# A change to a kernel

A Trainium2 kernel in raw Bass. Each change is traced through the code before it is run; then its result is given, and at the end why.

## The inputs

From the reference program:

~~~python
D_MODEL = 1024
BATCH = 1
SEQ = 512
DEPTH = 2
HEAD_DIM = 64
BLOCK = 128
EPS = 1e-6
NEG = -1e30
A_HEADS = 8
A_KV_HEADS = 2
IDX_HEADS = 8
IDX_DIM = 64
TOPK_MAX = 256
LRU_WIDTH = 512
LRU_BLOCKS = 8
CONV_WIDTH = 4
LRU_C = 8.0
C_HEADS = 8
Q_LORA = 256
KV_LORA = 128
QK_NOPE = 64
QK_ROPE = 32
V_DIM = 64
ROPE_THETA = 10000.0
D_HEADS = 8
D_KV_HEADS = 2
WINDOW = 128
N_BRANCH = 4
BRANCH_WIDTH = 512
N_ALIBI = A_HEADS + D_HEADS
D_FF = 2816
IN_SPLITS = (A_HEADS * HEAD_DIM, A_KV_HEADS * HEAD_DIM, A_KV_HEADS * HEAD_DIM,
             IDX_HEADS * IDX_DIM, IDX_DIM, IDX_HEADS,
             LRU_WIDTH, LRU_WIDTH,
             Q_LORA, KV_LORA + QK_ROPE,
             D_HEADS * HEAD_DIM, D_KV_HEADS * HEAD_DIM, D_KV_HEADS * HEAD_DIM,
             N_BRANCH * D_MODEL)
IN_WIDTH = sum(IN_SPLITS)
kernel_name = "hybrid_gated_dsa_rglru_mla_swa_macaron"
gather_rows = jax.vmap(lambda rows, idx: rows[idx])
~~~

The reference program's inputs, by name, type and shape:

~~~text
x: float32 [1, 512, 1024]
c: float32 [1, 1024]
w_ada: float32 [2, 1024, 9216]
b_ada: float32 [2, 9216]
norm_g: float32 [2, 6, 1024]
ffn1_w_in: float32 [2, 1024, 5632]
ffn1_w_out: float32 [2, 2816, 1024]
w_in: float32 [2, 1024, 7656]
conv_w: float32 [2, 4, 512]
conv_b: float32 [2, 512]
lru_wa: float32 [2, 8, 64, 64]
lru_ba: float32 [2, 512]
lru_wx: float32 [2, 8, 64, 64]
lru_bx: float32 [2, 512]
lru_lambda: float32 [2, 512]
mla_g_q: float32 [2, 256]
mla_g_kv: float32 [2, 128]
mla_w_uq: float32 [2, 256, 768]
mla_w_ukv: float32 [2, 128, 1024]
swa_sinks: float32 [2, 8]
w_branch: float32 [2, 4, 512, 1024]
w_out: float32 [2, 1024, 1024]
ffn2_w_in: float32 [2, 1024, 5632]
ffn2_w_out: float32 [2, 2816, 1024]
~~~

## The kernel

This version passes the check below. Parts that the changes do not touch are left out, as marked.

~~~python
from contextlib import ExitStack
import numpy as np
import concourse.bass as bass
from concourse import mybir
F32 = mybir.dt.float32
F32R = mybir.dt.float32r
ALU = mybir.AluOpType
ACT = mybir.ActivationFunctionType
AX_X = mybir.AxisListType.X
P = 128
DEPTH, D, T, FF = 2, 1024, 512, 2816
KD = D // P
TB = T // P
FT = FF // P
HEADS, HD = 8, 64
NOPE, ROPE = 64, 32
# ... lines 17 to 21 left out
C_SCALE = (NOPE + ROPE) ** -0.5
# ... lines 23 to 26 left out
RING, LEAD = 4, 3
# ... lines 28 to 37 left out
VTOK_BANK = {"D": 7, "A": 3}
# ... lines 39 to 43 left out
S_SLOTS, PT_SLOTS = 4, 3
PARTS = 4
def mixer_schedule():
    def quarters(units):
        for it in units:
# ... lines 49 to 68 left out
    def merge(n):
        for mp in range(KD // 2):
            yield ("gate", n, 2 * mp)
# ... lines 72 to 79 stand in the diff
        if n % 3 == 2:
            yield fill.pop(0)
    rounds = [("topk", b, r) for b in range(1, TB) for r in range(TOPK // 8)]
# ... lines 83 to 110 left out
MIXER = list(mixer_schedule())
# ... lines 112 to 118 left out
U_BANK = {it: c for c, it in enumerate(it for it in MIXER if it[0] in ("in", "gate"))}
# ... lines 120 to 124 left out
        _d += 2
V_USES = _d
FFN_UNITS = 2 * FT + FT
# ... lines 128 to 134 stand in the diff
ADA_GROUPS = KD
PE_ROWS = 2
ADA_ROWS = [[[], [0], [1], [2]], [[3], [4], [5, 6], [7]]]
ADA_LOADS = [[[], [0, 1], [2], [3]], [[4], [5], [6], [7]]]
C_IN = 32
def ada_chunks(l, f):
    return ADA_FFN[f] - (2 if f == 1 and l == DEPTH - 1 else 0)
# ... lines 142 to 144 left out
    def __init__(self, sem, per_layer, start=0):
        self.sem, self.per_layer, self.start = sem, per_layer, start
    def at(self, l, n):
        return l * self.per_layer + (self.start + n)
def trunk_kernel(nc, stream, ada, ada0, pars, par0, cvec, ccol, consts, mixc, lruw, x_in, out):
    with ExitStack() as ctx:
        base = 16512
        marks = {}
        def at(name, shape, dt, where):
            return nc.alloc_sbuf_tensor_at(name, shape, dt, offset=base + where)
        K = 1024
# ... lines 156 to 161 left out
        M0 = 96 * K
# ... lines 163 to 185 left out
        yH = [at(f"y_high{i}", [P, 4, T], F32R, M0 + 16 * K * i) for i in range(2)]
        yL = [at(f"y_low{i}", [P, 4, T], F32R, M0 + 16 * K * i + 8 * K) for i in range(2)]
        qN = at("q_nope", [P, HEADS // 2, T], F32, M0 + 16 * K)
        qR = at("q_rope", [P, HEADS // 4, T], F32, M0 + 24 * K)
# ... lines 190 to 195 stand in the diff
        mixcs = at("mixer_consts", [P, 4 * T + 2 * P], F32, M0 + 48 * K)
        dist, causal, rope_cos, rope_sin = (mixcs[:, i * T:(i + 1) * T] for i in range(4))
        window = mixcs[:, 4 * T:4 * T + 2 * P]
        S0 = M0 + 57 * K
# ... lines 200 to 205 left out
        V0 = M0 + 69 * K
        mL = at("merged_low", [P, KD, T], F32R, V0)
        iq = at("iq", [P, 4, T], F32, V0)
# ... lines 209 to 215 stand in the diff
        av = at("av", [P, T], F32, V0 + 17 * K)
        dq = at("dq", [P, 4, T], F32, V0)
        dk = at("dk", [P, T], F32, M0 + 54 * K)
        dv = at("dv", [P, T], F32, M0 + 52 * K)
# ... lines 220 to 251 left out
        wi = tiny("wi", TB * 8)
# ... lines 253 to 259 left out
        sxe, msx, rsx = wi[:, 28:28 + TB], rsum[:, 0:TB], rsum[:, TB:2 * TB]
        nsink = parv[:, PAR["sink"]:PAR["sink"] + HEADS]
        lruv4 = tiny("lru_vectors", 4 * LRU_T)
        hba, hbx, sp4, nsp4 = (lruv4[:, LRU_T * i:LRU_T * (i + 1)] for i in range(4))
        lt = [skt[:, LRU_T * i:LRU_T * (i + 1)] for i in range(4)]
        assert base + C0 + marks["at"] <= nc.sbuf_usable_end, base + C0 + marks["at"] - nc.sbuf_usable_end
# ... lines 266 to 276 stand in the diff
        silu_col_ready = sig("silu_col_ready", 0)
        start_sq = sig("start_squares", 0)
# ... lines 279 to 299 left out
        ffn_lo = sig("ffn_lo", 2 * FT, 2)
# ... lines 301 to 327 left out
        lru_in = sig("lru_w_in", 16)
        u_evicted = sig("u_evicted", len(U_BANK), 2)
# ... lines 330 to 336 stand in the diff
        wi_psum = sig("wi_psum", 1)
        wi_ready = sig("wi_ready", 1)
        NI = HEADS * (TB - 1)
        dots_ready = sig("dots_ready", NI)
# ... lines 341 to 370 left out
        sp_exp = sig("softplus_exp", 1)
        sp_in = sig("softplus_in", 1)
# ... lines 373 to 398 stand in the diff
            eng.matmul(o, a, rhs_l, start=False, stop=False)
            return eng.matmul(o, b, rhs_h, start=False, stop=last)
        def token_product(eng, o, slot, kt, lhs_h, lhs_l, first, last):
            a, b = wH[:, slot, kt * T:(kt + 1) * T], wL[:, slot, kt * T:(kt + 1) * T]
            eng.matmul(o, lhs_h, a, start=first, stop=False)
            eng.matmul(o, lhs_l, a, start=False, stop=False)
            return eng.matmul(o, lhs_h, b, start=False, stop=last)
# ... lines 406 to 408 left out
        def wait_y(eng, l, n, tb, u_last):
            if tb < TB - 1:
                eng.wait_ge(y_done.sem, y_done.at(l, (TB - 1) * n + tb + 1))
            else:
                wait_unit(eng, l, u_last)
        block = ctx.enter_context(nc.Block())
        @block.sync
        def _(sp):
            sp.dma_start(c_row[:, :], cvec.partition_broadcast(P)).then_inc(consts_in.sem, 16)
            sp.dma_start(parv[:, 0:3 * KD], par0).then_inc(consts_in.sem, 16)
            sp.dma_start(skt[:, 0:KD], ccol).then_inc(consts_in.sem, 16)
            sp.dma_start(ident[:, :], consts[:, 0:P]).then_inc(consts_in.sem, 16)
            for tb in range(TB):
                sp.dma_start(x[:, tb], x_in[:, tb]).then_inc(x_loaded[tb].sem, 16)
            for g in range(KD):
                sp.dma_start(ada_start[:, 2 * g:2 * g + 2], ada0[:, 2 * g:2 * g + 2]).then_inc(ada_start_in[g].sem, 16)
                if g == 0:
                    for u in range(LEAD):
                        sp.dma_start(raw[:, u], stream[u]).then_inc(raw_full[u].sem, 16)
            sp.dma_start(raw[:, LEAD], stream[LEAD]).then_inc(raw_full[LEAD].sem, 16)
# ... lines 429 to 438 stand in the diff
                sp.wait_ge(ada_used.sem, ada_used.at(l, n + s - 1))
                sp.dma_start(ada_raw[:, s % 2], src.rearrange("a b p n -> p (a b n)")).then_inc(
                    ada_full[s % 2].sem, 16)
            sp.wait_ge(silu_ready.sem, 1)
            sp.dma_start(silu_dram, silu_start[0:1, :]).then_inc(silu_saved.sem, 16)
            sp.wait_ge(silu_saved.sem, 16)
            def save_gain(l, n):
                sp.wait_ge(gain_vec.sem, gain_vec.at(l, n + 1))
                sp.dma_start(gain_dram.rearrange("a (k p) -> p (a k)", p=P), vecC[:, :],
                             allow_slow_non_contiguous=True).then_inc(gain_saved.sem, 16)
# ... lines 449 to 454 stand in the diff
            def load_chunk(l, f, i, opened=0):
                c = i + (ADA_OUT + 1) * f
                for half in range(2):
                    for j in range(4):
                        if half or j >= opened:
                            load_unit(l, U_FFN[f] + j + RING, 2 * i + half)
                        for s in ADA_LOADS[half][j]:
                            load_ada(s, ada[bass.ds(l * NADA + c, 1), s:s + 1], l, 8 * c)
            for l in range(DEPTH):
                for f in range(2):
# ... lines 465 to 475 left out
                    for v in range(FT):
# ... lines 477 to 479 left out
                        if v == LEAD + 1:
                            save_gain(l, 2 * f)
                        if v == LEAD + 3:
                            load_gain(l, 2 * f)
                    if f == 0:
                        wait_unit(sp, l, U_FFN[0] + FFN_UNITS - 1)
# ... lines 486 to 491 stand in the diff
                                load_gain(l, 1)
                            if it == ("in", "rg", 0):
                                sp.wait_ge(pv_done.sem, pv_done.at(l, NS // 2))
                                sp.dma_start(lru_w[:, :, :], lruw[bass.ds(l, 1)].rearrange("a p t n -> p (a t) n")
                                             ).then_inc(lru_in.sem, 16)
            for i in range(2 * TB):
                tb, half = i // 2, slice(T * (i % 2), T * (i % 2) + T)
                sp.wait_ge(x_ready.sem, x_ready.at(DEPTH - 1, 2 * TB * 2 + i + 1))
                sp.dma_start(out[:, tb, half], x[:, tb, half]).then_inc(stored.sem, 16)
            sp.wait_ge(stored.sem, 16 * 2 * TB)
# ... lines 502 to 555 left out
        def bank_of(it):
            return bank[{"ckv": 2, "misc": 3}.get(it[1], U_BANK[it] % 2)]
        def evict(s, l, it, dst, scale=1.0):
            wait_unit(s, l, U_OF[it])
            s.activation(dst, bank_of(it)[:, :], ACT.Copy, scale=scale).then_inc(u_evicted.sem, 1)
        def merged_high(s, l, m0):
            for m in (m0, m0 + 1):
                s.wait_ge(merged_ready.sem, merged_ready.at(l, m + 1))
                s.activation(mH[:, m], merged[:, m], ACT.Copy).then_inc(mhi_ready.sem, 1)
# ... lines 565 to 569 left out
        def scalar_mixer(s, l, split_high, squares_0):
            for it in MIXER:
# ... lines 572 to 575 left out
                if kind == "in":
                    name, j = it[1], it[2]
                    if name == "cq":
                        evict(s, l, it, latent[:, j])
                        if j == 1:
                            split_high(s, l, U_OF[it] + LEAD)
                    elif name == "ckv":
                        evict(s, l, it, latent[:, 2])
                    elif name == "misc":
                        for i in range(CN):
                            s.wait_ge(u_evicted.sem, u_evicted.at(l, i + 1))
# ... lines 587 to 597 stand in the diff
                        evict(s, l, it, ak[:, :])
                    elif name == "av":
                        evict(s, l, it, av[:, :])
                    elif name == "dq":
                        evict(s, l, it, dq[:, j], -A_SCALE)
                    elif name == "dk":
                        s.wait_ge(qr_evicted.sem, qr_evicted.at(l, HEADS // 4))
                        s.wait_ge(kr_ready.sem, kr_ready.at(l, 1))
# ... lines 606 to 617 left out
                elif kind == "gate":
# ... lines 619 to 626 left out
                    wait_unit(s, l, U_OF[it])
                    s.activation(gate_t[:, m % 2], bank[U_BANK[it] % 2][:, :], ACT.Tanh, scale=0.5
                                 ).then_inc(u_evicted.sem, 1)
                elif kind == "branch" and it[1] == "B" and it[2] > 0:
                    merged_high(s, l, 2 * it[2] - 2)
                elif kind == "cnorm":
                    for j in range(CN):
                        s.wait_ge(u_ready.sem, u_ready.at(l, j + 1))
# ... lines 635 to 643 stand in the diff
                            s.wait_ge(kv_done.sem, kv_done.at(l, t + 1))
                        else:
                            wait_unit(s, l, U_OF[it])
                        src = bank[4 + t % 4]
                        if t < HEADS // 2:
                            s.activation(kN[:, t], src[:, :], ACT.Copy).then_inc(kv_evicted.sem, 1)
                        else:
                            s.activation(vC[:, t - HEADS // 2], src[:, :], ACT.Copy).then_inc(kv_evicted.sem, 1)
                elif kind == "index":
                    b, h = it[1], it[2]
                    n = HEADS * (b - 1) + h
                    s.wait_ge(dots_ready.sem, dots_ready.at(l, n + 1))
# ... lines 656 to 665 left out
                elif kind == "att":
                    st = it[1]
                    blk = y_block(st)
                    if blk is not None:
                        s.wait_ge(pv_done.sem, pv_done.at(l, HEADS * (blk + 1) // 2))
                        cols = slice(blk % TB * P, (blk % TB + 1) * P)
# ... lines 672 to 860 left out
        def vector_mixer(v, l, diagonal, normalise, gain_build, gains_0):
            for it in MIXER:
# ... lines 863 to 875 left out
                elif kind == "cbcast":
                    v.wait_ge(rs_ready.sem, rs_ready.at(l, 1))
                    diagonal(diag2[:, 0], 0)
                    v.drain()
                    diagonal(diag2[:, 1], TB).then_inc(diag2_ready.sem, 1)
# ... lines 881 to 912 stand in the diff
                    n = HEADS * (b - 1) + h
                    w = P * (b + 1)
# ... lines 915 to 921 left out
                    else:
                        v.scalar_tensor_tensor(pick[b][:, :], relu_sb[:, n % 2, 0:w], wi[:, c:c + 1], pick[b][:, :],
                                               ALU.mult, ALU.add).then_inc(index_added.sem, 1)
# ... lines 925 to 939 left out
                elif kind == "branch":
                    n, mp = it[1], it[2]
                    wait_unit(v, l, U_OF[it])
                    for m in (2 * mp, 2 * mp + 1):
                        gate = gate_t[:, m % 2]
                        v.wait_ge(u_evicted.sem, u_evicted.at(l, U_BANK[("gate", n, m)] + 1))
# ... lines 946 to 1292 left out
        def out_stage(pe, l, n, u0, units, lhs_h, lhs_l, k_ready, banks_1):
            half = units // 2
            def step(q, kt, tb):
                a, j = q // half, q % half
                k = 2 * j + kt
                cols = slice(tb * P, (tb + 1) * P)
                return token_product(pe, bank[4 - 4 * a + tb][:, :], (u0 + q) % RING, kt, lhs_h[:, k, cols],
                                     lhs_l[:, k, cols], k == 0, k == units - 1)
            for q in range(units - RING):
                if q == half:
                    banks_1()
                slot = unit_ready(pe, l, u0 + q)
                for kt in range(2):
                    if q < half:
                        k_ready(2 * q + kt)
                    for tb in range(TB):
                        mm = step(q, kt, tb)
                mm.then_inc(unit_done[slot].sem, 1)
            if units == 2 * RING:
                banks_1()
            for tb in range(TB):
                for q in range(units - RING, units):
                    slot = unit_ready(pe, l, u0 + q)
                    for kt in range(2):
                        mm = step(q, kt, tb)
                    if tb == TB - 1:
                        mm.then_inc(unit_done[slot].sem, 1)
                if tb < TB - 1:
                    mm.then_inc(y_done.sem, 1)
        def opening(pe, l, n, units):
            def h_block(tb):
                pe.wait_ge(diag_ready.sem, diag_ready.at(l, TB * n + tb + 1))
                for j in range(KD):
                    at = 2 * P * (j % 2) + P * (tb % 2)
                    mm = pe.matmul(bank[4 + j // 2][:, at:at + P], x[:, tb, j * P:(j + 1) * P], diag[:, tb],
                                   start=True, stop=True)
                    if tb % 2 and j % 2:
                        mm.then_inc(tr_ready.sem, 1)
            def products(pair, k):
                cols = slice(2 * P * pair, 2 * P * (pair + 1))
                pe.wait_ge(h_ready.sem, h_ready.at(l, h_at(n) + KD * pair + k + 1))
                for j, slot in enumerate(slots):
                    mm = product(pe, bank[j][:, cols], slot, k * P, slice(0, P), hH[:, k, cols], hL[:, k, cols], k == 0,
                                 k == KD - 1)
                    if pair == 1 and k == KD - 1:
                        mm.then_inc(unit_done[slot].sem, 1)
# ... lines 1339 to 1351 left out
        def first_opening(pe):
# ... lines 1353 to 1363 left out
            def x_tile(j):
                if j >= 4:
                    pe.wait_ge(start_hu.sem, j - 3)
                for tb in range(TB):
                    mm = pe.transpose(bank[4 + j % 4][:, tb * P:(tb + 1) * P], x_start[:, tb, j * P:(j + 1) * P],
                                      ident[:, :])
                mm.then_inc(start_tr.sem, 1)
# ... lines 1371 to 1379 left out
            for k in range(KD):
# ... lines 1381 to 1387 left out
                for j, slot in enumerate(slots):
                    mm = product(pe, bank[j][:, :], slot, k * P, slice(0, P), hH[:, k], hL[:, k], k == 0, k == KD - 1)
                    if k == KD - 1:
                        mm.then_inc(unit_done[slot].sem, 1)
                if PE_ROWS - 1 <= k < KD - 2:
                    fill(1, 3)
        def tensor_mixer(pe, l):
            opening(pe, l, 0, [U_OF[it] for it in MIXER[:LEAD]])
            for it in MIXER[LEAD:]:
                if it[0] == "part":
                    part, it = it[2], it[1]
                    steps = range(part * KD // PARTS, (part + 1) * KD // PARTS)
                else:
                    steps = range((PARTS - 1) * KD // PARTS if it in PARTED else 0, KD)
                first, last = steps[0] == 0, steps[-1] == KD - 1
                kind = it[0]
                if kind in ("in", "gate"):
                    slot = U_OF[it] % RING
                    c = U_BANK[it]
                    if first:
                        unit_ready(pe, l, U_OF[it])
                        if it[1] != "misc":
                            pe.wait_ge(u_evicted.sem, u_evicted.at(l, c - 1))
                    for k in steps:
                        mm = product(pe, bank_of(it)[:, :], slot, k * P, slice(0, P), hH[:, k], hL[:, k], k == 0,
                                     k == KD - 1)
                    if last:
                        mm.then_inc(unit_done[slot].sem, 1)
                elif kind == "cstats":
                    for j in range(CN):
                        col = 8 if j == 2 else 0
                        pe.wait_ge(sq_ready.sem, sq_ready.at(l, j + 1))
                        for tb in range(TB):
                            mm = pe.matmul(bank[7][:, col + tb:col + tb + 1], latent_sq[j][:, tb * P:(tb + 1) * P],
                                           ones[:, 0:1], start=j == 0 and tb == 0, stop=True, skip_group_check=True)
                        mm.then_inc(sq_used.sem, 1)
                elif kind == "cbcast":
                    pe.wait_ge(diag2_ready.sem, diag2_ready.at(l, 1))
                    for i in range(2):
                        mm = pe.matmul(bank[5 + i][:, :], ones[:, :], diag2[:, i].rearrange("p t n -> p (t n)"),
                                       start=True, stop=True)
                    mm.then_inc(bc_ready.sem, 1)
                elif kind == "uq":
# ... lines 1431 to 1452 stand in the diff
                        if t < HEADS // 2:
                            mm = product(pe, o[:, :], slot, P * t, slice(0, P), yH[0][:, 2], yL[0][:, 2],
                                         True, True)
                        else:
                            tb = slice((t - HEADS // 2) * P, (t - HEADS // 2 + 1) * P)
# ... lines 1458 to 1460 left out
                            mm = pe.matmul(o[:, :], yH[0][:, 2, tb], vl, start=False, stop=True)
                        mm.then_inc(kv_done.sem if t < 7 else unit_done[slot].sem, 1)
                elif kind == "wi":
                    pe.wait_ge(u_evicted.sem, u_evicted.at(l, U_BANK[("in", "misc", 0)] + 1))
                    for tb in range(TB):
                        mm = pe.transpose(bank[3][:, tb * P:(tb + 1) * P], misc[:, tb * P:(tb + 1) * P], ident[:, :])
                    mm.then_inc(wi_psum.sem, 1)
                elif kind == "index":
# ... lines 1469 to 1475 stand in the diff
                        pe.wait_ge(wi_ready.sem, wi_ready.at(l, 1))
                    if n >= 4 and n % 2 == 0:
                        pe.wait_ge(relu_ready.sem, relu_ready.at(l, n - 2))
# ... lines 1479 to 1485 stand in the diff
                    pe.wait_ge(u_evicted.sem, u_evicted.at(l, U_BANK[("in", {"A": "av", "D": "dv"}[br], 0)] + 1))
                    pe.wait_ge(u_evicted.sem, u_evicted.at(l, U_BANK[("in", "ckv", 0)] + 1))
                    if br == "A":
                        pe.wait_ge(shifted.sem, shifted.at(l, STEPS))
                    for tb in range(TB):
                        mm = pe.transpose(bank[VTOK_BANK[br]][:, tb * P:(tb + 1) * P], src[:, tb * P:(tb + 1) * P], ident[:, :])
                    mm.then_inc(vt_psum.sem, 1)
# ... lines 1493 to 1495 left out
                    latent_scores(pe, l, it[1])
                elif kind == "pv":
                    tensor_values(pe, l, it[1])
                elif kind == "branch":
                    n, mp = it[1], it[2]
                    slot = U_OF[it] % RING
                    if first:
                        unit_ready(pe, l, U_OF[it])
                    i = Y_OF[n]
                    if mp == 0 and first:
                        if n == "B":
# ... lines 1507 to 1511 left out
                    for step in steps:
# ... lines 1513 to 1516 left out
                        mm = product(pe, bank[2 + use % 2][:, :], slot, step * P, slice(0, P), yH[i][:, k], yL[i][:, k],
                                     k == 0, k == 3)
                    if last:
                        mm.then_inc(unit_done[slot].sem, 1)
# ... lines 1521 to 1530 left out
                elif kind == "out" and it[1] == 0:
# ... lines 1532 to 1535 left out
                    def banks_1():
                        pe.wait_ge(v_evicted.sem, v_evicted.at(l, V_USES))
                        pe.wait_ge(u_evicted.sem, u_evicted.at(l, len(U_BANK)))
# ... lines 1539 to 1541 left out
        def latent_scores(pe, l, g):
# ... lines 1543 to 1547 left out
            for i in range(4):
                rows = slice(64 * (i % 2), 64 * (i % 2) + 64)
                pe.matmul(score_bank(g + i)[:, 0:P * nk], qN[rows, (h + i) // 2, q], kN[rows, (h + i) // 2, kk],
                          start=True, stop=False)
            for i in range(4):
                rows = slice(32 * i, 32 * i + 32)
                pe.matmul(score_bank(g + i)[:, 0:P * nk], qR[rows, h // 4, q], kR[rows, kk], start=False,
                          stop=True).then_inc(scores_ready.sem, 1)
        def tensor_attention(pe, l, st):
            if st < NS:
                g = st
                br, b, h, k0, nk = keys(g)
# ... lines 1560 to 1565 stand in the diff
                    pe.wait_ge(u_evicted.sem, u_evicted.at(l, U_BANK[("in", "ak", 0)] + 1))
                q = slice(b * P, (b + 1) * P)
                kk = slice(k0 * P, (k0 + nk) * P)
                if br != "C" and g % 2 == 0:
                    pe.wait_ge(shifted.sem, shifted.at(l, g))
                    qq, kx = (aq, ak) if br == "A" else (dq, dk)
                    for i in range(2):
                        rows = slice(64 * i, 64 * i + 64)
                        pe.matmul(bank[4 + (g + i) % 2][:, 0:P * nk], qq[rows, h, q], kx[rows, kk], start=True,
                                  stop=True).then_inc(scores_ready.sem, 1)
            if TR_LAG <= st < NS + TR_LAG:
# ... lines 1577 to 1581 left out
                for i in range(nk):
                    mm = pe.transpose(bank[6][:, i * P:(i + 1) * P], s_sb[:, g % S_SLOTS, i * P:(i + 1) * P],
                                      ident[:, :])
                mm.then_inc(pt_ready.sem, 1)
        def tensor_values(pe, l, st):
# ... lines 1587 to 1589 left out
            if pair == 0 and g > 1:
                pe.wait_ge(ylo_ready.sem, ylo_ready.at(l, g // HEADS))
            if g % STEPS == 1:
                pe.wait_ge(vt_ready.sem, vt_ready.at(l, max(1, g // STEPS)))
            for i in range(keys(g)[4]):
                for e in range(2):
# ... lines 1596 to 1598 left out
                    mm = pe.matmul(bank[7][HD * e:HD * e + HD, pair * P:(pair + 1) * P], vv,
                                   pt_sb[(g - 1 + e) % PT_SLOTS][:, i * P:(i + 1) * P], start=i == 0,
                                   stop=i == nk - 1)
            mm.then_inc(pv_done.sem, 1)
        @block.tensor
        def _(pe):
# ... lines 1605 to 1609 left out
            for l in range(DEPTH):
                for f in range(2):
                    u0 = U_FFN[f]
                    def turn(i, units=range(4)):
                        for j in units:
# ... lines 1615 to 1617 left out
                            for k in range(KD):
                                mm = product(pe, bank[j][:, :], slot, k * P, slice(0, P), hH[:, k], hL[:, k], k == 0,
                                             k == KD - 1)
                            mm.then_inc(unit_done[slot].sem, 1)
# ... lines 1622 to 1640 left out
def _mixer_units(w_in, w_uq, w_ukv, w_branch, w_out):
    splits = {}
    at = 0
    for name, n in (("a_q", 512), ("a_k", 128), ("a_v", 128), ("i_q", 512), ("i_k", 64), ("i_w", 8), ("r_x", 512),
                    ("r_g", 512), ("c_q", 256), ("c_kv", 160), ("d_q", 512), ("d_k", 128), ("d_v", 128),
                    ("gates", 4096)):
# ... lines 1647 to 1661 stand in the diff
               "rx": "r_x", "rg": "r_g"}[name]]
        return o + P * j + r(P)
    branch_at = {n: i for i, n in enumerate("ABCD")}
    out = []
    for it in MIX_UNITS:
# ... lines 1667 to 1670 left out
        elif it[0] == "out":
            half, j = it[1] // (KD // 2), it[1] % (KD // 2)
            out.append(w_out.reshape(KD // 2, 2, P, 2, D // 2)[j, :, :, half].transpose(1, 0, 2).reshape(1, P, -1))
        elif it[0] == "branch":
            w = w_branch[branch_at[it[1]]]
            if it[1] in "AD":
                w = w[np.concatenate([pairs(0, j) for j in range(4)])]
            out.append(np.concatenate([_tile(w, P * (2 * it[2] + m) + r(P)) for m in range(2)], axis=2))
# ... lines 1679 to 1686 stand in the diff
                                          np.concatenate([P * h + 64 + r(64) for h in range(HEADS)])]))
    return out
def _feature_major(a):
    return np.ascontiguousarray(a).reshape(-1, P).T
def _constants():
    q = np.arange(P)[:, None]
# ... lines 1693 to 1697 left out
    half = ROPE // 2
# ... lines 1699 to 1701 left out
    rope_cos = np.tile(np.concatenate([cos, cos]), (4, 1))
    rope_sin = np.tile(np.concatenate([-sin, sin]), (4, 1))
    mixc = np.concatenate([dist, causal, rope_cos, rope_sin, window], axis=1)
    return np.concatenate([np.eye(P), np.ones((P, P))], axis=1).astype(np.float32), mixc.astype(np.float32)
def kernel(**inputs):
# ... lines 1707 to 1747 left out
    args = [nc.dram_tensor(k, v.shape, F32, kind="ExternalInput").ap() for k, v in arrays.items()]
    args.append(nc.dram_tensor("out", (P, TB, D), F32, kind="ExternalOutput").ap())
# ... lines 1750 to 1753 left out
~~~

## The check

Each version is built for the chip and then run in the instruction-level simulator with its race detector on. The run must end, and the outputs must be finite and agree with the reference within bounds. A version can fail by a data race, a semaphore race, a deadlock, NaN or inf, wrong values, a read of memory that it has not written, or a refusal by the build. The simulator fills memory that was never written with NaN and refuses most reads of bytes that still belong to an earlier tile. The race detector takes semaphore waits and drains, with what follows from them, as order. Queue order serves between TensorE's matmuls and transposes, except in the row-tile case below; on another engine it does not order a compute instruction's write after an earlier compute instruction's read, whatever the distance. It also counts as data races, when nothing orders them, two engines on one PSUM bank and 32-partition quadrant, reads included; two matmuls from different row tiles of one tiling mode into one bank and quadrant; and two Pool instructions in which different Q7 cores both read or both write the same 16 partitions, the cores being counted from each operand's start partition. A wait on an engine's compute instruction covers its earlier compute instructions. Most reads of SBUF or PSUM bytes last written under another tensor's name are refused, padding included.

## Change 1, to the kernel above

~~~diff
--- before.py
+++ after.py
@@ -72,8 +72,8 @@
             yield ("gate", n, 2 * mp + 1)
             yield ("branch", n, mp)
     yield from [("in", "cq", 0), ("in", "cq", 1), ("in", "ckv", 0), ("in", "misc", 0), ("cstats",), ("in", "iq", 0),
-                ("cbcast",), ("in", "iq", 1), ("cnorm",), ("in", "iq", 2), ("uq", 0), ("in", "iq", 3), ("uq", 1),
-                ("in", "ik", 0), ("krope",), ("ukv",), ("wi",)]
+                ("cbcast",), ("in", "iq", 1), ("cnorm",), ("in", "iq", 2), ("uq", 0), ("krope",), ("in", "iq", 3),
+                ("qrope", 0), ("uq", 1), ("ukv",), ("qrope", 1), ("wi",)]
     fill = list(quarters([("in", "dk", 0), ("in", "dv", 0)]))
     for n in range(HEADS * (TB - 1)):
         yield ("index", n // HEADS + 1, n % HEADS)
@@ -128,7 +128,6 @@
 U_FFN = (0, FFN_UNITS + len(MIX_UNITS))
 U_MIX = FFN_UNITS
 UNITS = 2 * FFN_UNITS + len(MIX_UNITS)
-assert UNITS % RING == 0
 U_OF = {it: U_MIX + i for i, it in enumerate(MIX_UNITS)}
 ADA_FFN = (5, 3)
 ADA_OUT = ADA_FFN[0]
@@ -190,6 +189,8 @@
         kR = at("k_rope", [P, T], F32, M0 + 28 * K)
         kN = at("k_nope", [P, HEADS // 2, T], F32, M0 + 40 * K)
         vC = at("v_mla", [P, TB, T], F32, X0)
+        q_raw = at("q_rope_raw", [P, T], F32, M0 + 30 * K)
+        q_swap = at("q_rope_swapped", [P, T], F32, M0 + 38 * K)
         latent = at("latent", [P, 3, T], F32, M0 + 32 * K)
         merged = at("merged", [P, KD, T], F32, M0 + 32 * K)
         mH = at("merged_high", [P, KD, T], F32R, M0)
@@ -209,7 +210,7 @@
         ik = at("ik", [P, T], F32, V0 + 8 * K)
         pick = {b: at(f"pick{b}", [P, P * (b + 1)], F32, V0 + 10 * K + 64 + 4 * P * [0, 0, 2, 5][b]) for b in range(1, TB)}
         misc = at("misc", [P, T], F32, V0 + 15 * K)
-        rope_tmp = at("rope_tmp", [P, T], F32, V0 + 17 * K)
+        k_swap = at("k_rope_swapped", [P, T], F32, V0 + 17 * K)
         aq = at("aq", [P, 4, T], F32, Z0)
         ak = at("ak", [P, T], F32, V0 + 8 * K + 64)
         v_tok = {"D": at("v_tok_d", [P, TB, P], F32, V0 + 15 * K), "A": at("v_tok_a", [P, TB, P], F32, M0 + 52 * K)}
@@ -266,11 +267,10 @@
         bank = [ctx.enter_context(nc.psum_tensor(f"bank{i}", [P, T], F32)) for i in range(8)]
         def sig(name, per_layer, start=0):
             return Signal(ctx.enter_context(nc.semaphore(name)), per_layer, start)
-        per_slot = UNITS // RING
-        raw_full = [sig(f"raw_full{i}", 16 * per_slot) for i in range(RING)]
-        hi_ready = [sig(f"hi_ready{i}", per_slot) for i in range(RING)]
-        lo_ready = [sig(f"lo_ready{i}", per_slot, 1) for i in range(RING)]
-        unit_done = [sig(f"unit_done{i}", per_slot, 1) for i in range(RING)]
+        raw_full = [sig(f"raw_full{i}", 0) for i in range(RING)]
+        hi_ready = [sig(f"hi_ready{i}", 0) for i in range(RING)]
+        lo_ready = [sig(f"lo_ready{i}", 0, 1) for i in range(RING)]
+        unit_done = [sig(f"unit_done{i}", 0, 1) for i in range(RING)]
         consts_in = sig("consts_in", 0)
         x_loaded = [sig(f"x_loaded{i}", 0) for i in range(TB)]
         late_in = sig("late_consts_in", 0)
@@ -330,7 +330,10 @@
         v_evicted = sig("v_evicted", V_USES, 2)
         qn_evicted = sig("q_nope_evicted", HEADS // 2)
         qr_evicted = sig("q_rope_evicted", HEADS // 4)
-        uq_done = sig("uq_done", HEADS - 2)
+        uq_done = sig("uq_done", 4)
+        q_raw_ready = sig("q_rope_raw_ready", 2)
+        q_swapped = sig("q_rope_swapped", 2 * 16 * 8)
+        k_swapped = sig("k_rope_swapped", 16 * 2)
         kv_done = sig("kv_done", 7)
         kv_evicted = sig("kv_evicted", 8)
         kr_ready = sig("k_rope_ready", 1)
@@ -373,26 +376,24 @@
         lru_params = sig("lru_params", 1)
         stored = sig("stored", 0)
         def use_of(l, u):
-            if u >= UNITS:
-                l, u = l + 1, u - UNITS
-            return l, u % RING, u // RING
+            return (l * UNITS + u) % RING, (l * UNITS + u) // RING
         def split_high(eng, l, u, i=0):
-            l, slot, n = use_of(l, u)
-            eng.wait_ge(raw_full[slot].sem, raw_full[slot].at(l, 16 * (n + i + 1)))
-            eng.wait_ge(unit_done[slot].sem, unit_done[slot].at(l, n + i))
+            slot, n = use_of(l, u)
+            eng.wait_ge(raw_full[slot].sem, raw_full[slot].at(0, 16 * (n + i + 1)))
+            eng.wait_ge(unit_done[slot].sem, unit_done[slot].at(0, n + i))
             eng.activation(wH[:, slot], raw[:, slot], ACT.Copy).then_inc(hi_ready[slot].sem, 1)
         def split_low(eng, l, u, i=0):
-            l, slot, n = use_of(l, u)
-            eng.wait_ge(hi_ready[slot].sem, hi_ready[slot].at(l, n + i + 1))
+            slot, n = use_of(l, u)
+            eng.wait_ge(hi_ready[slot].sem, hi_ready[slot].at(0, n + i + 1))
             eng.tensor_tensor(wL[:, slot], raw[:, slot], wH[:, slot].bitcast(F32), ALU.subtract
                               ).then_inc(lo_ready[slot].sem, 1)
         def unit_ready(eng, l, u, i=0):
-            l, slot, n = use_of(l, u)
-            eng.wait_ge(lo_ready[slot].sem, lo_ready[slot].at(l, n + i + 1))
+            slot, n = use_of(l, u)
+            eng.wait_ge(lo_ready[slot].sem, lo_ready[slot].at(0, n + i + 1))
             return slot
         def wait_unit(eng, l, u, i=0):
-            l, slot, n = use_of(l, u)
-            eng.wait_ge(unit_done[slot].sem, unit_done[slot].at(l, n + i + 1))
+            slot, n = use_of(l, u)
+            eng.wait_ge(unit_done[slot].sem, unit_done[slot].at(0, n + i + 1))
         def product(eng, o, slot, col, rows, rhs_h, rhs_l, first, last):
             a, b = wH[rows, slot, col:col + P], wL[rows, slot, col:col + P]
             eng.matmul(o, a, rhs_h, start=first, stop=False)
@@ -429,10 +430,10 @@
             sp.dma_start(ones[:, :], consts[:, P:2 * P]).then_inc(late_in.sem, 16)
             sp.dma_start(all_par[:, :, :], pars).then_inc(late_in.sem, 16)
             def load_unit(l, u, i=0):
-                ll, slot, n = use_of(l, u)
-                if ll == DEPTH:
+                slot, n = use_of(l, u)
+                if l * UNITS + u >= DEPTH * UNITS:
                     return
-                sp.wait_ge(lo_ready[slot].sem, lo_ready[slot].at(ll, n + i))
+                sp.wait_ge(lo_ready[slot].sem, lo_ready[slot].at(0, n + i))
                 src = stream[bass.ds(l * UNITS + u + RING * i, 1)]
                 sp.dma_start(raw[:, slot], src.rearrange("a p n -> p (a n)")).then_inc(raw_full[slot].sem, 16)
             def load_ada(s, src, l, n):
@@ -449,6 +450,12 @@
             def load_gain(l, n):
                 sp.wait_ge(gain_saved.sem, gain_saved.at(l, 16 * (n + 1)))
                 sp.dma_start(gain[:, :], gain_dram.partition_broadcast(P)).then_inc(gain_ready.sem, 16)
+            def swap_queries(l, u):
+                sp.wait_ge(q_raw_ready.sem, q_raw_ready.at(l, u + 1))
+                half = ROPE // 2
+                for i in range(8):
+                    sp.dma_start(q_swap[half * i:half * i + half, :], q_raw[half * (i ^ 1):half * (i ^ 1) + half, :]
+                                 ).then_inc(q_swapped.sem, 16)
             def load_silu(l, f):
                 sp.wait_ge(ada_free.sem, ada_free.at(l, f + 1))
                 sp.dma_start(silu_c[:, :], silu_dram.partition_broadcast(P)).then_inc(silu_in.sem, 16)
@@ -486,6 +493,13 @@
                         sp.dma_start(mixcs[:, :], mixc).then_inc(mixc_in.sem, 16)
                         for it in MIX_UNITS:
                             load_unit(l, U_OF[it] + RING)
+                            if U_OF[it] == U_OF[("in", "misc", 0)] + LEAD:
+                                sp.wait_ge(u_evicted.sem, u_evicted.at(l, U_BANK[("in", "misc", 0)] + 1))
+                                sp.dma_start(k_swap[64:80, :], misc[80:96, :]).then_inc(k_swapped.sem, 16)
+                                sp.dma_start(k_swap[80:96, :], misc[64:80, :]).then_inc(k_swapped.sem, 16)
+                            for u in range(2):
+                                if U_OF[it] == U_OF[("uq", u)] + LEAD:
+                                    swap_queries(l, u)
                             if U_OF[it] == U_OF[("gate", "B", 0)] + LEAD + 1:
                                 save_gain(l, 1)
                             if U_OF[it] == U_OF[("gate", "B", 0)] + LEAD + 3:
@@ -587,11 +601,11 @@
                             s.activation(latent_sq[i], latent[:, i], ACT.Square).then_inc(sq_ready.sem, 1)
                         split_high(s, l, U_OF[it] + LEAD - 1)
                         split_high(s, l, U_OF[it] + LEAD)
+                        wait_unit(s, l, U_OF[it])
+                        s.activation(ik[64:128, :], bank_of(it)[0:64, :], ACT.Copy)
                         evict(s, l, it, misc[:, :])
                     elif name == "iq":
                         evict(s, l, it, iq[:, j])
-                    elif name == "ik":
-                        evict(s, l, it, ik[:, :])
                     elif name == "aq":
                         evict(s, l, it, aq[:, j], -A_SCALE)
                     elif name == "ak":
@@ -635,9 +649,14 @@
                         s.activation(yH[0][:, j], tu[:, j % 2], ACT.Copy).then_inc(hh_ready.sem, 1)
                 elif kind == "uq":
                     for i in range(2):
-                        s.wait_ge(uq_done.sem, uq_done.at(l, 3 * it[1] + i + 1))
+                        s.wait_ge(uq_done.sem, uq_done.at(l, 2 * it[1] + i + 1))
                         s.activation(qN[:, 2 * it[1] + i], bank[4 + i][:, :], ACT.Copy, scale=-C_SCALE
                                      ).then_inc(qn_evicted.sem, 1)
+                    wait_unit(s, l, U_OF[it])
+                    if it[1] == 1:
+                        s.wait_ge(qr_evicted.sem, qr_evicted.at(l, 1))
+                    s.activation(q_raw[:, :], bank[6 + it[1]][:, :], ACT.Copy, scale=-C_SCALE
+                                 ).then_inc(q_raw_ready.sem, 1)
                 elif kind == "ukv":
                     for t in range(8):
                         if t < 7:
@@ -881,32 +900,31 @@
                 elif kind == "cnorm":
                     v.wait_ge(bc_ready.sem, bc_ready.at(l, 1))
                     normalise(l)
-                elif kind == "uq":
+                elif kind == "qrope":
+                    u = it[1]
+                    v.wait_ge(q_raw_ready.sem, q_raw_ready.at(l, u + 1))
+                    v.tensor_tensor(qR[:, u], q_raw[:, :], rope_cos, ALU.mult)
+                    v.wait_ge(q_swapped.sem, q_swapped.at(l, 16 * 8 * (u + 1)))
+                    v.tensor_tensor(q_swap[:, :], q_swap[:, :], rope_sin, ALU.mult)
+                    v.drain()
+                    v.tensor_tensor(qR[:, u], qR[:, u], q_swap[:, :], ALU.add).then_inc(qr_evicted.sem, 1)
+                    v.drain()
+                elif kind == "krope":
+                    v.drain()
                     v.wait_ge(mixc_in.sem, mixc_in.at(l, 16))
-                    u = it[1]
-                    v.wait_ge(uq_done.sem, uq_done.at(l, 3 * u + 3))
-                    v.scalar_tensor_tensor(qR[:, u], bank[6][:, :], -C_SCALE, rope_cos, ALU.mult, ALU.mult)
-                    wait_unit(v, l, U_OF[it])
-                    v.scalar_tensor_tensor(rope_tmp[:, :], bank[7][:, :], -C_SCALE, rope_sin, ALU.mult, ALU.mult)
-                    v.drain()
-                    v.tensor_tensor(qR[:, u], qR[:, u], rope_tmp[:, :], ALU.add).then_inc(qr_evicted.sem, 1)
-                    v.drain()
-                elif kind == "krope":
-                    v.drain()
                     v.wait_ge(u_evicted.sem, u_evicted.at(l, U_BANK[("in", "misc", 0)] + 1))
-                    v.tensor_tensor(rope_tmp[64:96, :], misc[64:96, :], rope_cos[64:96, :], ALU.mult)
-                    v.tensor_tensor(rope_tmp[96:128, :], misc[96:128, :], rope_sin[96:128, :], ALU.mult)
-                    v.drain()
-                    v.tensor_copy(kR[64:96, :], rope_tmp[96:128, :])
+                    v.tensor_tensor(kR[64:96, :], misc[64:96, :], rope_cos[64:96, :], ALU.mult)
+                    v.wait_ge(k_swapped.sem, k_swapped.at(l, 16 * 2))
+                    v.tensor_tensor(k_swap[64:96, :], k_swap[64:96, :], rope_sin[64:96, :], ALU.mult)
                     v.drain()
                     for quad in (0, 1, 3):
-                        v.tensor_tensor(kR[32 * quad:32 * quad + 32, :], rope_tmp[64:96, :], kR[64:96, :], ALU.add)
-                    v.drain()
-                    v.tensor_tensor(kR[64:96, :], rope_tmp[64:96, :], kR[64:96, :], ALU.add).then_inc(kr_ready.sem, 1)
+                        v.tensor_tensor(kR[32 * quad:32 * quad + 32, :], k_swap[64:96, :], kR[64:96, :], ALU.add)
+                    v.drain()
+                    v.tensor_tensor(kR[64:96, :], k_swap[64:96, :], kR[64:96, :], ALU.add).then_inc(kr_ready.sem, 1)
                 elif kind == "wi":
                     v.wait_ge(wi_psum.sem, wi_psum.at(l, 1))
                     v.tensor_copy(wi[:, :].rearrange("p (t h) -> p t h", t=TB),
-                                  bank[3][:, :].rearrange("p (t n) -> p t n", t=TB)[:, :, 0:8]).then_inc(wi_ready.sem, 1)
+                                  bank[3][:, :].rearrange("p (t n) -> p t n", t=TB)[:, :, 96:104]).then_inc(wi_ready.sem, 1)
                     v.drain()
                 elif kind == "index":
                     b, h = it[1], it[2]
@@ -1431,22 +1449,20 @@
                     slot = unit_ready(pe, l, U_OF[it])
                     if it[1] == 0:
                         pe.wait_ge(h_ready.sem, h_ready.at(l, H_C + CN))
-                    for i in range(4):
+                    for i in range(3):
                         if it[1] == 1 and i < 2:
                             pe.wait_ge(qn_evicted.sem, qn_evicted.at(l, i + 1))
-                        elif it[1] == 1:
-                            pe.wait_ge(qr_evicted.sem, qr_evicted.at(l, 1))
                         for k in range(2):
-                            mm = product(pe, bank[4 + i][:, :], slot, (2 * i + k) * P, slice(0, P), yH[0][:, k],
+                            mm = product(pe, bank[4 + i if i < 2 else 6 + it[1]][:, :], slot, (2 * i + k) * P, slice(0, P), yH[0][:, k],
                                          yL[0][:, k], k == 0, k == 1)
-                        mm.then_inc(uq_done.sem if i < 3 else unit_done[slot].sem, 1)
+                        mm.then_inc(uq_done.sem if i < 2 else unit_done[slot].sem, 1)
                 elif kind == "ukv":
                     slot = unit_ready(pe, l, U_OF[it])
                     for t in range(8):
                         if t < 2:
                             pe.wait_ge(qn_evicted.sem, qn_evicted.at(l, 2 + t + 1))
                         elif t < 4:
-                            pe.wait_ge(qr_evicted.sem, qr_evicted.at(l, 2))
+                            pe.wait_ge(q_raw_ready.sem, q_raw_ready.at(l, t - 1))
                         else:
                             pe.wait_ge(kv_evicted.sem, kv_evicted.at(l, t - 3))
                         o = bank[4 + t % 4]
@@ -1469,7 +1485,7 @@
                     b, h = it[1], it[2]
                     n = HEADS * (b - 1) + h
                     if n == 0:
-                        pe.wait_ge(u_evicted.sem, u_evicted.at(l, U_BANK[("in", "ik", 0)] + 1))
+                        pe.wait_ge(u_evicted.sem, u_evicted.at(l, U_BANK[("in", "iq", 3)] + 1))
                         pe.wait_ge(kv_evicted.sem, kv_evicted.at(l, 6))
                     if n == 2:
                         pe.wait_ge(kv_evicted.sem, kv_evicted.at(l, 8))
@@ -1479,7 +1495,7 @@
                     for i in range(2 if n % 2 == 0 else 0):
                         rows = slice(64 * i, 64 * i + 64)
                         pe.matmul(bank[4 + (n + i) % 4][:, 0:P * (b + 1)], iq[rows, h // 2, b * P:(b + 1) * P],
-                                  ik[rows, 0:P * (b + 1)], start=True, stop=True).then_inc(dots_ready.sem, 1)
+                                  (misc, ik)[i][rows, 0:P * (b + 1)], start=True, stop=True).then_inc(dots_ready.sem, 1)
                 elif kind == "vtok":
                     br = it[1]
                     src = {"A": av, "D": dv}[br]
@@ -1560,6 +1576,7 @@
                 if g == 0:
                     pe.wait_ge(relu_ready.sem, relu_ready.at(l, NI))
                     pe.wait_ge(kr_ready.sem, kr_ready.at(l, 1))
+                    pe.wait_ge(qr_evicted.sem, qr_evicted.at(l, 2))
                 elif g == STEPS:
                     pe.wait_ge(u_evicted.sem, u_evicted.at(l, U_BANK[("in", "dq", 3)] + 1))
                 elif g == 2 * STEPS:
@@ -1647,15 +1664,12 @@
         splits[name] = at
         at += n
     r = np.arange
-    swapped = np.r_[ROPE // 2:ROPE, 0:ROPE // 2]
     pairs = lambda o, j: np.r_[o + 64 * j + r(64), o + 64 * (j + 4) + r(64)]
     def cols(name, j):
         s = splits
         if name == "misc":
             kr = s["c_kv"] + P
-            return np.r_[np.tile(s["i_w"] + r(8), 8), kr + r(ROPE), kr + swapped]
-        if name == "ik":
-            return np.tile(s["i_k"] + r(64), 2)
+            return np.r_[s["i_k"] + r(64), kr + r(ROPE), np.tile(s["i_w"] + r(8), 4)]
         if name in ("aq", "dq"):
             return pairs(s[name[0] + "_q"], j)
         o = s[{"cq": "c_q", "ckv": "c_kv", "iq": "i_q", "ak": "a_k", "av": "a_v", "dk": "d_k", "dv": "d_v",
@@ -1679,8 +1693,8 @@
         elif it[0] == "uq":
             heads = [96 * (4 * it[1] + i) for i in range(4)]
             groups = [np.concatenate([h + r(NOPE) for h in heads[0:2]]), np.concatenate([h + r(NOPE) for h in heads[2:4]]),
-                      np.concatenate([h + NOPE + r(ROPE) for h in heads]),
-                      np.concatenate([h + NOPE + swapped for h in heads])]
+                      np.concatenate([h + NOPE + r(ROPE) for h in heads])]
+            groups.append(groups[-1])
             out.append(np.concatenate([_tile(w_uq, g) for g in groups], axis=2))
         else:
             out.append(_tile(w_ukv, np.r_[np.concatenate([P * h + r(64) for h in range(HEADS)]),
~~~

### Trace

1. Hunks in order.
   - Schedule: `("in","ik",0)` goes, `("qrope", u)` comes, `krope` moves earlier.
   - `assert UNITS % RING == 0` is deleted.
   - SBUF: `q_raw` at M0+30K, `q_swap` at M0+38K, `rope_tmp` renamed `k_swap` at V0+17K.
   - Ring semaphores `raw_full`, `hi_ready`, `lo_ready`, `unit_done` get per_layer 0.
   - `uq_done` becomes 4 per layer; new `q_raw_ready`, `q_swapped`, `k_swapped`.
   - `use_of` and its callers use absolute unit numbers `l * UNITS + u`; `load_unit` likewise.
   - SP gains `swap_queries` and two `k_swap` DMAs.
   - ACT: the misc unit also fills `ik[64:128]`; uq evicts `q_raw`.
   - Vector: `qrope`, `krope`, `wi` columns 96:104.
   - TensorE: uq has three products (banks 4, 5, 6 or 7), ukv waits, index reads `(misc, ik)[i]`, and attention waits `qr_evicted`.
   - Host: misc columns are i_k, kr, i_w times 4; the ik case goes, and the uq group is padded.

2. Bytes of the new buffers. Each is 512 * 4 = 2 KiB. `kR` is M0+28K to 30K and `q_raw` 30K to 32K. `latent` is 3 * 2 KiB, 32K to 38K; `q_swap` is 38K to 40K; `kN` starts at 40K. There is no overlap among the latent-branch buffers. `yL[1]` and `merged` alias them, just as they alias `qN` and `kN`.

3. Key rotation. Misc rows are 0:64 i_k, 64:96 kr, 96:128 i_w. SP waits for the misc eviction, then fills `k_swap[64:80]` from `misc[80:96]` and `[80:96]` from `[64:80]`, 16 each. Vector waits at 32, the full count. `rope_sin` is `[-sin, sin]`, which fits swapped halves. Both inputs of each add start at partition 64, so no quadrant rule is touched. The last in-place add follows a drain. `wi` reads transposed columns 96:104, which are i_w. This place closes.

4. Query rotation. ACT writes `q_raw` and increments `q_raw_ready` to 1; eight DMAs bring `q_swapped` to 128; vector waits 128, multiplies, drains, adds and increments `qr_evicted`. For u = 1, ACT first waits `qr_evicted` 1, which follows the 128 wait, so the eight DMA reads and vector's reads of `q_raw` are done. The second eight DMAs follow `q_raw_ready` 2, hence follow the reads of `q_swap`. Can two DMA batches mix on the semaphore? No, by that chain. `dk` at M0+54K overwrites `rope_sin` only after `qr_evicted` 2 and `kr_ready`.

5. Banks of uq and ukv. The u = 0 raw product uses bank 6, u = 1 bank 7. ukv t = 2 (bank 6) waits `q_raw_ready` 1 and t = 3 (bank 7) waits 2. `uq_done` counts 2 per unit and the waits are 2u+i+1. These agree. The index matmul with i = 0 reads `misc[0:64]`, i = 1 reads `ik[64:128]`; the wait on the iq 3 eviction covers ACT's earlier writes of both.

6. Unit count. The old assert held, so the old UNITS was a multiple of 4. FFN_UNITS is 3 * 22 = 66, and both halves give 132. The schedule loses exactly one weight unit, ik; `qrope` carries no weights in the host code. UNITS is therefore 3 modulo 4. In layer 0 `(0 + u) % 4` equals `u % 4`. In layer 1 the slot from `use_of` is `(u + 3) % 4`. Does every user of a slot follow?

7. Users outside `use_of`. `out_stage` has `token_product(pe, bank[...], (u0 + q) % RING, ...)` in `step`, unchanged, while `slot = unit_ready(pe, l, u0 + q)` returns the new slot. `tensor_mixer` has `slot = U_OF[it] % RING` for in and gate and for branch, discarding what `unit_ready` returns. None of these is in the diff. For absolute unit A in layer 1, the slot read is `(A + 1) % 4`.

8. First meeting: the down projection of FFN 0, layer 1, with units = 22 and half = 11. At q = 15, u0 + q with A's slot s makes PE wait `lo_ready[s]`, then read `wH[:, s+1]` and `wL[:, s+1]`. That slot is rewritten for unit A+1 by ACT (`split_high`) and vector (`split_low`). Of PE's progress, those writes wait only for `unit_done` of A-3, which has been incremented. Could another wait order PE behind them? `k_ready` is called only for q < 11; the split for A+1 at q = 15 waits for the unit at q = 12 to finish, so it comes after the last `k_ready`. The wait on `lo_ready` for A covers ACT up to that unit's high split and vector up to its low split, not the next ones. `banks_1` runs at q = 11, also earlier. So PE's read of slot s+1 and the write of unit A+1 are unordered. The Trainium skill describes engines as independent processors ordered only by semaphores, and calls unsynchronised access to the same memory a hazard.

9. Tail of the same stage: for tb = 0 the unit q = 18 reads the slot of q = 19 before `unit_ready` for 19. The same exposure appears there. The values would be wrong too, as weights of another unit enter the sum.

10. Later, in layer 1's mixer: misc is the first unit after the opening. PE increments `unit_done[U_OF % 4]`, the slot of A+1, but ACT's `wait_unit` for misc looks at slot A. The missing increment comes only from unit A+3. Unit iq 1 (A+2, c = 5) waits `u_evicted.at(l, 4)`; with start 2 that means four real evictions, misc among them. PE cannot reach A+3 and ACT cannot evict misc: a hang, if execution gets there.

11. Weighing. The rotation, layout and bank changes close. The stale `% RING` expressions fail in layer 1. The hang in the mixer lies after the FFN 0 down projection, where the unordered reads of the weight ring already occur; wrong values would be seen only at the end. The forecast is a data race first, with deadlock as the second candidate.

Verdict before the run: it fails with a data race (chance of passing: 3 in 100).

### Result

The version failed with a data race.

~~~text
RaceCondition: Single-core race (core 0)
READ(w_high_53) without proper synchronization with prior op WRITE(w_high_53) which is Activation instruction #964, but this READ is only synchronized with Activation instructions through #962.
Prior Instruction I-4051 : ACT Activation wait:S[unit_done0]>=R[Activation_tmp_4045] out=[dt.float32r@w_high_53_set:[[4096, 128], [1, 1024]]] in=[dt.float32@w_raw_52_set:[[4096, 128], [1, 1024]], 0, 1, 0] func=ActivationFunctionType.Copy  update:S[hi_ready0]++1
Current Instruction I-16758 :  PE Matmult wait:S[ffn_lo]>=47 out=[dt.float32@bank4_set:[[512, 128], [1, 512]]] in=[dt.float32r@w_high_53_set:[[4096, 128], [1, 512]], dt.float32r@ffn_high_55_set:[[11264, 128], [1, 128]]] start_tensor_calc=True stop_tensor_calc=False tile_size=(128, 128) tile_position=(0, 0) 
~~~

## Trying a fix

Step 7 found it. `ffn_lo` >= 47 is 44 + 2 + 1: layer 1, FFN 0, k = 0, so q = 0. PE reads slot 0 (44 % 4) of `w_high_53`, while `unit_ready` waited on slot 3. Activation #964 is unordered. All three slot expressions need `use_of`.

~~~diff
--- before.py
+++ after.py
@@ -1315,5 +1315,5 @@
                 k = 2 * j + kt
                 cols = slice(tb * P, (tb + 1) * P)
-                return token_product(pe, bank[4 - 4 * a + tb][:, :], (u0 + q) % RING, kt, lhs_h[:, k, cols],
+                return token_product(pe, bank[4 - 4 * a + tb][:, :], use_of(l, u0 + q)[0], kt, lhs_h[:, k, cols],
                                      lhs_l[:, k, cols], k == 0, k == units - 1)
             for q in range(units - RING):
@@ -1421,5 +1421,5 @@
                 kind = it[0]
                 if kind in ("in", "gate"):
-                    slot = U_OF[it] % RING
+                    slot = use_of(l, U_OF[it])[0]
                     c = U_BANK[it]
                     if first:
@@ -1515,5 +1515,5 @@
                 elif kind == "branch":
                     n, mp = it[1], it[2]
-                    slot = U_OF[it] % RING
+                    slot = use_of(l, U_OF[it])[0]
                     if first:
                         unit_ready(pe, l, U_OF[it])
~~~

PE now reads and releases the slot whose `lo_ready` it waited on, in the down projection, the input and gate units and the branch units. That also closes the hang of step 10. No count or byte changes. Layer 0's mixer ran before the message without a report, which supports the new rotations. Left are slot expressions in left-out lines and the output values, which were not yet compared. A pass is likely. Chance of passing: 86 in 100.

The patched version passed the check.

The pass confirms that the slot fix is enough in the simulator: no race and no hang in either layer, and final outputs within bounds. The patched version was not run on a chip. The patch cures the fault; it adds no wait and gives up no part of the change or overlap. The two `tensor_mixer` replacements were not tested apart from the `step` one. The printed lines show no other `% RING` slot expression outside `use_of`.

## Why change 1 failed

The slot waited for, the slot read and the slot released must be one. The code sets this rule, and the Trainium skill's overview gives the ordering one: engines run unsynchronised except through semaphores. Before the change `UNITS` was a multiple of `RING`, as the deleted assert required, so a `% RING` of the layer's own unit number named the right slot in both layers. A chip would meet the fault too: in layer 1 even a lucky order multiplies by another unit's weights.

The trace in hindsight. The forecast was right. Steps 6 and 7 decided it: `UNITS` 3 modulo 4 against unchanged `% RING`. Step 8 is false in one place: "First meeting: the down projection of FFN 0, layer 1" is followed by "at q = 15", but the reported read is at q = 0, already unordered after its `k_ready` wait. Its mechanism, PE ordered behind unit A but not A+1, fits the message. Step 2 has a slip that decides nothing: `yL[1]` (M0+24K to 32K) and `merged` (M0+32K to 48K) do not alias `qN` (M0+16K to 24K), which `yH[1]` aliases; `yL[1]` covers `qR`, `kR` and `q_raw`, and `merged` covers `latent`, `q_swap` and `kN`. Step 6 rests on the deleted assert, since the mixer unit list is not fully printed; the slots in the message agree with it. Step 10's hang, misc releasing slot 1 while ACT waits on slot 0, was not reached by the failing run; the patched version does not have it. The pass also supports steps 3 to 5 in the simulator.

To carry over. When a change makes the unit count per layer no longer a multiple of the ring size, check every remaining `% RING` and every `unit_done[slot]` increment against the slot that `use_of` gives in the second layer.
